# A change to a kernel

A Trainium2 kernel in raw Bass. Each change is traced through the code before it is run; then its result is given, and at the end why.

## The inputs

From the reference program:

~~~python
D_MODEL = 2048
BATCH = 1
SEQ = 256
DEPTH = 2
CHUNK = 64
Q_BLOCK = 128
N_MIXERS = 2
N_MLA_LAYERS = (DEPTH + 1) // 2
N_FOX_LAYERS = DEPTH // 2
MLA_HEADS = 16
MLA_Q_LORA = 512
MLA_KV_LORA = 512
MLA_NOPE_DIM = 128
MLA_ROPE_DIM = 64
MLA_V_DIM = 128
ROPE_THETA = 10000.0
FOX_HEADS = 16
FOX_HEAD_DIM = D_MODEL // FOX_HEADS
D_FF = -(-8 * D_MODEL // (3 * 256)) * 256
DEEPNORM_ALPHA = (2 * DEPTH) ** 0.25
DEEPNORM_BETA = (8 * DEPTH) ** -0.25
LN_EPS = 1e-5
RMS_EPS = 1e-6
kernel_name = "hybrid_mla_fox_deepnorm_adaln_trunk"
~~~

The reference program's inputs, by name, type and shape:

~~~text
x: float32 [1, 256, 2048]
c: float32 [1, 2048]
positions: int32 [1, 256]
ada_w: float32 [2, 2048, 12288]
ada_b: float32 [2, 12288]
ln1_g: float32 [2, 2048]
ln1_b: float32 [2, 2048]
ln2_g: float32 [2, 2048]
ln2_b: float32 [2, 2048]
ffn_w1: float32 [2, 2048, 5632]
ffn_w3: float32 [2, 2048, 5632]
ffn_w2: float32 [2, 5632, 2048]
mla_w_down: float32 [1, 2048, 1088]
mla_q_norm: float32 [1, 512]
mla_w_uq: float32 [1, 512, 3072]
mla_kv_norm: float32 [1, 512]
mla_w_uk: float32 [1, 512, 2048]
mla_w_uv: float32 [1, 512, 2048]
mla_w_o: float32 [1, 2048, 2048]
fox_w_in: float32 [1, 2048, 6160]
fox_b_f: float32 [1, 16]
fox_w_o: float32 [1, 2048, 2048]
~~~

## The kernel

This version passes the check below. Parts that the changes do not touch are left out, as marked.

~~~python
from contextlib import ExitStack
import numpy as np
import concourse.bass as bass
from concourse import mybir
F32 = mybir.dt.float32
F32R = mybir.dt.float32r
I32 = mybir.dt.int32
ALU = mybir.AluOpType
ACT = mybir.ActivationFunctionType
P = 128
D = 2048
S = 256
T = S // P
KC = D // P
# ... lines 15 to 33 left out
NB = 512
UC = 2
# ... lines 36 to 38 left out
MODS = 6
SH_A, SC_A, G_A, SH_F, SC_F, G_F = range(MODS)
FF_PASSES = [6, 5]
assert sum(FF_PASSES) * NB == D_FF
U_CHUNKS = max(FF_PASSES) * NB // P
# ... lines 44 to 52 left out
TICKS = H + 3
PAIRS = KC // UC
FIRST_OUT = 2 * PAIRS - 2
SPLIT = 4
# ... lines 57 to 62 left out
TWIN = 32
TOTAL = sum(PROJ) + 1 + 2 * (4 * PAIRS + 3 * D_FF // P * 4 // UC)
LAST_DOWN = TOTAL - 4 * FF_PASSES[-1] * 4 // UC
ADA_HEAD = 2 * KC
ADA_ORDER = ([(0, q, c) for c in range(KC) for q in (SC_A, SH_A)]
             + [(0, G_A, c) for c in range(KC)]
# ... lines 69 to 75 stand in the diff
ADA_LOW_UNTIL = 80
def ada_slots():
    slots = []
    for n in range(len(ADA_ORDER)):
        if n < ADA_HEAD:
            slots.append(n % 7)
        elif n < ADA_WIDE_UNTIL:
            slots.append((2, 0, 1, 7, 8)[(n - ADA_HEAD) % 5])
        elif n < ADA_GATE_UNTIL:
            slots.append((2, 0, 1)[(n - ADA_WIDE_UNTIL) % 3])
        elif n < ADA_LOW_UNTIL:
# ... lines 87 to 91 left out
def ada_loads(n):
    return sum(s == ADA_SLOT[n] for m, s in enumerate(ADA_SLOT[:n + 1]) if m != ADA_HEAD - 1)
def ada_slot_free(n):
    return max((m + 1 for m in range(n) if ADA_SLOT[m] == ADA_SLOT[n]), default=0)
def ada_last(slot):
    return 1 + max(n for n, s in enumerate(ADA_SLOT) if s == slot)
def ada_end(layer, part):
    return 1 + max(n for n, (l, q, c) in enumerate(ADA_ORDER) if (l, q) == (layer, part))
class Place:
    def __init__(self):
        self.unit = self.pe = self.block = self.turn = self.turn_act = self.step = self.ada = 0
# ... lines 103 to 105 left out
def tick_gaps(layer, i):
    if i < H - HG:
        return (1, 1, 0, 0) if layer == 0 else (2, 2, 2, 0)
    if i < TICKS - 1:
# ... lines 110 to 114 left out
def one_ada(i):
    return i % 4 == 2 and i < H
GATE_TICK = H // 2 + 1
def two_pi_parts():
    left, parts = 2 * np.pi, []
    for _ in range(4):
# ... lines 121 to 125 left out
def trunk(nc, A, rows, out):
    x_d = A["x"][0].rearrange("(t p) d -> p t d", p=P)
    out_d = out[0].rearrange("(t p) d -> p t d", p=P)
    base = -(-nc.sbuf_base // 32) * 32
    at = [base]
    def place_at(name, shape, dt, offset):
        return nc.alloc_sbuf_tensor_at(name, shape, dt, offset=offset)
    def new(name, shape, dt=F32):
        here = at[0]
        at[0] += -(-int(np.prod(shape[1:])) * 4 // 32) * 32
        return place_at(name, shape, dt, here)
    KB = 1024
    a0 = at[0]
    hT_hi = new("hT_hi", [P, KC, S], F32R)
    hT_lo = new("hT_lo", [P, KC, S], F32R)
# ... lines 141 to 145 left out
    b0 = at[0]
    at[0] += 48 * KB
# ... lines 148 to 165 left out
    uT_hi = place_at("uT_hi", [P, U_CHUNKS, S], F32R, b0)
    uT_lo = place_at("uT_lo", [P, U_CHUNKS, S], F32R, b0 + 24 * KB)
    sums = place_at("sums", [P, T, NB], F32, b0 + 44 * KB)
    assert 24 + 4 * FF_PASSES[-1] <= 44
    c0 = at[0]
# ... lines 171 to 178 left out
    silu_all = place_at("silu", [P, T, NB], F32, c0)
# ... lines 180 to 187 left out
    d0 = at[0]
    tmp = new("tmp", [P, 2, NB])
    rope_t = place_at("rope_t", [P, 4, T * HG * RH], F32, d0)
    ident = new("ident", [P, P])
# ... lines 192 to 204 left out
    spare = new("spare", [P, 1])
# ... lines 206 to 226 left out
    assert at[0] <= nc.sbuf_usable_end, (at[0], nc.sbuf_usable_end)
# ... lines 228 to 241 left out
    def silu_of(n, i):
        return sums if (n, i) == (0, 0) else silu_all
    def o_chunk(layer, h):
        if layer == 0 or h >= H - HG:
            return hT_hi[:, h, :], hT_lo[:, h, :]
        return early_o_hi[:, h, :], early_o_lo[:, h, :]
    with ExitStack() as ctx:
        ps = ctx.enter_context(nc.psum_tensor("ps", [P, 8, NB], F32))
        def sem(name):
            return ctx.enter_context(nc.semaphore(name))
# ... lines 252 to 270 left out
        ada_done = sem("ada_done")
# ... lines 272 to 278 left out
        units_used = sem("units_used")
        pair_read = [sem(f"pair_read{i}") for i in range(2)]
# ... lines 281 to 295 left out
        nmean_ready = sem("nmean_ready")
        norm_dve = sem("norm_dve")
        norm_act = sem("norm_act")
        xa_updated = sem("xa_updated")
        gate_row = sem("gate_row")
# ... lines 301 to 306 stand in the diff
        logf_ready = sem("logf_ready")
        logf_in = sem("logf_in")
        expf = sem("expf")
        qk_turned = sem("qk_turned")
        qp_turned = sem("qp_turned")
# ... lines 312 to 328 left out
        block = ctx.enter_context(nc.Block())
# ... lines 330 to 340 left out
        def ends(layer):
            return END if layer == LAYERS - 1 else SPLIT
# ... lines 343 to 345 left out
        def _(sp):
            pl = Place()
            sp.dma_start(c_bc[0:1, :], A["c"]).then_inc(c_in, 16)
            sp.dma_start(cols[:, :], A["cols"]).then_inc(cols_in, 16)
            sp.dma_start(pos_i[:, :], A["pos"]).then_inc(small_in, 16)
            sp.dma_start(inv[:, :], A["inv_freq"].partition_broadcast(P)).then_inc(small_in, 16)
            sp.dma_start(bf[:, :], A["fox_b_f"][0].partition_broadcast(P)).then_inc(small_in, 16)
            sp.dma_start(xa[:, :, :], x_d).then_inc(x_in, 16)
            for c in range(KC):
                if c >= DOWN_SLOTS:
                    sp.wait_ge(down_used, c - DOWN_SLOTS + 1)
                sp.dma_start(down_w[:, c % DOWN_SLOTS, :], A["mla_w_down"][0, c * P:(c + 1) * P, :]
                             ).then_inc(down_in[c % DOWN_SLOTS], 16)
            def load(source):
                s = pl.unit % RING
                if pl.unit >= RING:
                    sp.wait_ge(lo_ready, pl.unit - RING + 1)
                sp.dma_start(raw[:, s, 0:source.shape[-1]], source).then_inc(raw_in[s], 16)
                pl.unit += 1
            def load_ln(k, names, layer, wait, value):
                sp.wait_ge(wait, value)
                for j, name in enumerate(names):
                    sp.dma_start(ln_bc[:, j, :], A[name][layer].partition_broadcast(P)
                                 ).then_inc(ln_in, 16)
            def load_out(layer, w):
                for m in range(2 * PAIRS):
                    b, j = out_unit(m)
                    load(w[b * PAIRS + j])
                for n in range(2 * PAIRS, 4 * PAIRS):
                    if n == 2 * PAIRS + RING:
                        load_ln(2 * layer, ("ln1_g", "ln1_b"), layer, o_lo, H * (layer + 1))
                    load(w[n])
            def load_ffn(l):
                first = 0
# ... lines 380 to 393 stand in the diff
                        u_turned = pl.unit + 3
                    for b in range(4):
                        for j in range(4 * nb // UC):
                            if first > 0 and b == 1 and j == 0:
                                load_ln(2 * l + 1, ("ln2_g", "ln2_b"), l, units_used, u_turned)
                            load(A["ffn_w2"][l, b * (D_FF // P // UC) + 4 * first // UC + j])
                    first += nb
            sp.wait_ge(ada_in[ADA_SLOT[ADA_HEAD - 2]], 16 * ada_loads(ADA_HEAD - 2))
            for g in range(GROUPS):
                for b in range(2):
                    for j in range(2):
                        load(A["mla_w_uq"][0, (2 * g + b) * 2 + j])
                for name in ("mla_w_uk", "mla_w_uv"):
                    for j in range(2):
                        load(A[name][0, g * 2 + j])
            load_out(0, A["mla_w_o"][0])
            load_ffn(0)
            for g in range(GROUPS):
                for b in range(3):
                    for j in range(PAIRS):
                        load(A["fox_w_in"][0, (b * GROUPS + g) * PAIRS + j])
                    if g == 0 and b == 0:
                        load(A["fox_w_f"])
            load_out(1, A["fox_w_o"][0])
# ... lines 418 to 425 left out
        def _(pool):
            def load_ada(n):
                l, q, c = ADA_ORDER[n]
                if ada_slot_free(n):
                    pool.wait_ge(ada_done, ada_slot_free(n))
                if ADA_SLOT[n] >= 9:
                    pool.wait_ge(units_used, PROJ[0])
                elif ADA_SLOT[n] >= 7 and not ada_slot_free(n):
                    pool.wait_ge(down_used, KC)
                if n == ADA_HEAD - 1:
                    w = ada_buffer(n)
                    pool.dma_start(w[:, 0:D // 2], A["ada_w"][l, q, c, :, 0:D // 2]).then_inc(ada_first_half, 16)
                    pool.dma_start(w[:, D // 2:D], A["ada_w"][l, q, c, :, D // 2:D]).then_inc(ada_other_half, 16)
                else:
                    pool.dma_start(ada_buffer(n), A["ada_w"][l, q, c]).then_inc(ada_in[ADA_SLOT[n]], 16)
            for n in range(7):
                load_ada(n)
            nc.gpsimd.memset(ident[:, :], 0.0).then_inc(consts, 1)
# ... lines 444 to 448 left out
            nc.gpsimd.affine_select(out=ident[:, :], in_=ident[:, :], compare_op=ALU.not_equal,
                                    fill=1.0, base=0, pattern=[[-1, P]],
                                    channel_multiplier=1).then_inc(consts, 1)
            nc.gpsimd.affine_select(out=tri[:, 0:P], in_=tri[:, 0:P], compare_op=ALU.is_ge,
                                    fill=0.0, base=0, pattern=[[1, P]],
                                    channel_multiplier=-1).then_inc(consts, 1)
            for o in (0, 2 * P):
                nc.gpsimd.memset(mla_mask[0:CHUNK, o + CHUNK:o + P], MASKED).then_inc(consts, 1)
                nc.gpsimd.affine_select(out=fox_mask[:, o:o + P], in_=fox_mask[:, o:o + P],
                                        compare_op=ALU.is_ge, fill=MASKED, base=0,
                                        pattern=[[-1, P]], channel_multiplier=1).then_inc(consts, 1)
# ... lines 460 to 462 left out
        def _(act):
            pl = Place()
            def widths():
                for layer in range(LAYERS):
# ... lines 467 to 470 left out
                    for _ in range(4 * PAIRS):
                        yield UNIT
                    for _ in range(3 * D_FF // P * 4 // UC):
                        yield UNIT
            width = list(widths())
            def split():
                s, n = pl.unit % RING, width[pl.unit]
                act.wait_ge(raw_in[s], 16 * (pl.unit // RING + 1))
                if pl.unit >= TOTAL - STASH:
                    act.wait_ge(units_used, LAST_DOWN)
                elif pl.unit >= RING:
                    act.wait_ge(units_used, pl.unit - RING + 1)
# ... lines 483 to 492 left out
            def units(n):
                for _ in range(n):
                    pl.pe += 1
                    ahead()
            def free_pair(ins):
                ins.then_inc(pair_read[pl.block % 2], 1)
                pl.block += 1
            def evict(dst, scale=1.0):
                act.wait_ge(units_used, pl.pe)
# ... lines 502 to 506 left out
            def turn_affine(first):
                act.wait_ge(turned, pl.turn + 1)
                act.wait_ge(turned_out, pl.turn - 1)
                for c in range(UC):
                    i, o = (x[:, c * S:(c + 1) * S] for x in (ps[:, 4 + pl.turn % 2, :],
                                                              tmp[:, pl.turn % 2, :]))
                    n = first + c
                    ins = nc.scalar.activation(o, i, ACT.Identity, scale=gcol[:, 0, n:n + 1],
                                               bias=gcol[:, 1, n:n + 1])
                ins.then_inc(turned_act, 1)
                pl.turn += 1
                pl.turn_act += 1
            def half_affine(first, half):
                if half == 0:
                    act.wait_ge(turned, pl.turn + 1)
                    act.wait_ge(turned_out, pl.turn - 1)
                for c in range(UC * half, UC * (half + 1)):
                    i, o = (x[:, c * P:(c + 1) * P] for x in (ps[:, 4 + pl.turn % 2, :],
                                                              tmp[:, pl.turn % 2, :]))
                    n = first + c
                    ins = nc.scalar.activation(o, i, ACT.Identity, scale=gcol[:, 0, n:n + 1],
                                               bias=gcol[:, 1, n:n + 1])
                if half == 0:
                    ins.then_inc(act_split, 1)
                else:
                    ins.then_inc(turned_act, 1)
                    pl.turn += 1
                    pl.turn_act += 1
            def turn_plain(dst, chunk):
                act.wait_ge(turned, pl.turn + 1)
                nc.scalar.activation(flat(dst)[:, chunk * S:(chunk + UC) * S], ps[:, 4 + pl.turn % 2, :],
                                     ACT.Copy).then_inc(turned_act, 1)
                pl.turn += 1
                pl.turn_act += 1
# ... lines 541 to 553 left out
            def load_sqrt():
                nc.scalar.activation(spare[:, :], ident[:, 0:1], ACT.Sqrt)
# ... lines 556 to 559 left out
            def norm_turn(k):
# ... lines 561 to 565 left out
                half_affine(0, 0)
                half_affine(0, 1)
                half_affine(4, 0)
                half_affine(4, 1)
                split()
                normalise(k, 0, 2 * NB, D)
                deviation(k, 1)
                normalise(k, 1, NB, 2 * NB)
                half_affine(0, 0)
                half_affine(0, 1)
                normalise(k, 1, 2 * NB, D)
                half_affine(4, 0)
# ... lines 578 to 592 stand in the diff
                    split()
                deviation(3, 0)
                for n in range(OUT_PIECES):
                    normalise(3, 0, n * NB, (n + 1) * NB)
                pl.pe += END
                deviation(3, 1)
                act.wait_ge(nmean_ready, T * 3 + 2)
                nc.scalar.activation(diag, ident[:, :], ACT.Copy, scale=rstd[:, 1:2]).then_inc(diag_ready, 1)
# ... lines 601 to 627 left out
            def gate_out(layer, q):
                act.wait_ge(ada_done, ada_end(layer, q))
# ... lines 630 to 635 left out
            def attention(layer):
                rotary = layer == 0
                done = [GROUP_UNITS[layer]]
                def gap(n):
                    for _ in range(n):
# ... lines 641 to 650 left out
                def o_high(i):
                    act.wait_ge(pv_done, H * layer + i + 1)
                    if layer == 0 and i == H // 2:
                        act.wait_ge(ada_done, ada_last(7))
                    nc.scalar.activation(o_chunk(layer, i)[0], ps[:, 7, 0:S], ACT.Copy
                                         ).then_inc(o_hi, 1)
                for i in range(TICKS):
# ... lines 658 to 704 left out
                    if i == H:
                        act.wait_ge(ada_done, ada_last(2))
                        gate_in()
                o_high(H - 1)
                gap(gaps[3])
            def w_o():
# ... lines 711 to 720 stand in the diff
                            units(PAIRS)
                        act.wait_ge(units_used, pl.pe)
                        pair = pl.block % 2
                        act.wait_ge(pair_read[1 - pair], pair_uses(pl.block, 1 - pair))
                        for t in range(T):
# ... lines 726 to 737 stand in the diff
                    for b in range(2):
                        turn_plain(uT_hi, (nb - 1) * 4 + UC * b)
                    if n == 0:
                        gate_in()
                    units(4 * 4 * nb // UC - 2 - ends(l) * (n == len(FF_PASSES) - 1))
# ... lines 743 to 745 left out
            nc.scalar.activation(c_bc[0:1, :], c_bc[0:1, :], ACT.Silu).then_inc(c_active, 1)
# ... lines 747 to 755 left out
            for c in range(KC):
# ... lines 757 to 759 left out
                act.wait_ge(ada_done, 2 * c + 2)
# ... lines 761 to 807 left out
            units(PAIRS - SPLIT)
# ... lines 809 to 827 left out
        def _(dve):
            pl = Place()
            total = sum(PROJ) + 1 + 2 * (4 * PAIRS + 3 * D_FF // P * 4 // UC)
            def mark(ins):
                ins.then_inc(dve_step, 1)
                pl.step += 1
            def own():
                dve.wait_ge(dve_step, pl.step)
# ... lines 836 to 858 left out
            def units(n):
                for _ in range(n):
                    pl.pe += 1
                    ahead()
            def ada(n=1):
                for _ in range(n):
                    if pl.ada == len(ADA_ORDER):
                        return
                    l, q, c = ADA_ORDER[pl.ada]
                    q += l * MODS
                    w = ada_buffer(pl.ada)
                    if pl.ada == ADA_HEAD - 1:
                        dve.wait_ge(ada_first_half, 16)
                        nc.vector.tensor_tensor_reduce(w[:, 0:D // 2], w[:, 0:D // 2], c_bc[:, 0:D // 2], 1.0,
                                                       adab_col[:, q, c:c + 1], ALU.mult, ALU.add,
                                                       mod[:, q, c:c + 1]).then_inc(ada_half_done, 1)
                        dve.wait_ge(ada_other_half, 16)
                        dve.wait_ge(ada_half_done, 1)
                        nc.vector.tensor_tensor_reduce(w[:, D // 2:D], w[:, D // 2:D], c_bc[:, D // 2:D], 1.0,
                                                       mod[:, q, c:c + 1], ALU.mult, ALU.add,
                                                       mod[:, q, c:c + 1]).then_inc(ada_done, 1)
                        pl.ada += 1
                        continue
                    dve.wait_ge(ada_in[ADA_SLOT[pl.ada]], 16 * ada_loads(pl.ada))
                    nc.vector.tensor_tensor_reduce(w, w, c_bc[:, :], 1.0, adab_col[:, q, c:c + 1],
                                                   ALU.mult, ALU.add, mod[:, q, c:c + 1]
                                                   ).then_inc(ada_done, 1)
                    pl.ada += 1
            def units_with_ada(n, spare=0):
                for k in range(n):
                    units(1)
                    if pl.pe % 3 == 0 and k < n - spare:
                        ada()
            def turn_affine(first):
                dve.wait_ge(turned_act, pl.turn_act + 1)
                o = slice(first * S, (first + UC) * S)
                src = tmp[:, pl.turn % 2, :]
                chain(nc.vector.tensor_copy(flat(hT_hi)[:, o], src))
                nc.vector.tensor_tensor(flat(hT_lo)[:, o], src, flat(hT_hi)[:, o].bitcast(F32),
                                        ALU.subtract).then_inc(turned_out, 1)
                pl.turn += 1
                pl.turn_act += 1
            def half_affine(t, first, half):
                if half == 0:
                    dve.wait_ge(act_split, pl.halves + 1)
                    pl.halves += 1
                else:
                    dve.wait_ge(turned_act, pl.turn_act + 1)
                c = first + UC * half
                hi, lo = (x[:, c:c + UC, t * P:(t + 1) * P] for x in (hT_hi, hT_lo))
                src = tmp[:, pl.turn % 2, UC * half * P:UC * (half + 1) * P].rearrange(
                    "p (c s) -> p c s", c=UC)
                chain(nc.vector.tensor_copy(hi, src))
                ins = nc.vector.tensor_tensor(lo, src, hi.bitcast(F32), ALU.subtract)
                if half == 0:
                    ins.then_inc(h_split, 1)
                else:
                    ins.then_inc(turned_out, 1)
                    pl.turn += 1
                    pl.turn_act += 1
            def turn_plain(hi, lo, chunk):
                dve.wait_ge(turned_act, pl.turn_act + 1)
                o = slice(chunk * S, (chunk + UC) * S)
                nc.vector.tensor_tensor(flat(lo)[:, o], ps[:, 4 + pl.turn % 2, :],
                                        flat(hi)[:, o].bitcast(F32), ALU.subtract
                                        ).then_inc(turned_out, 1)
                pl.turn += 1
                pl.turn_act += 1
# ... lines 927 to 950 left out
            def residual(col, last, raw=False):
                dve.wait_ge(units_used, pl.pe)
# ... lines 953 to 958 left out
                ins.then_inc(pair_read[pair], 1)
                pl.block += 1
                dve.wait_ge(pair_read[pair], pair_uses(pl.block, pair))
                for t in range(T):
                    x = xa[:, t, col * NB:(col + 1) * NB]
                    mark(add_to(x, tmp[:, t, :], raw))
                if last:
                    own()
                    for t in range(T):
                        mark(nc.vector.bn_stats(stats[:, t, col * 6:(col + 1) * 6],
# ... lines 969 to 976 stand in the diff
                                              mod[:, q + sc, a:b], ALU.mult))
                chain(nc.vector.tensor_tensor(gcol[:, 1, a:b], ln_col[:, part + 1, layer, a:b],
                                              mod[:, q + sc, a:b], ALU.mult))
                return nc.vector.tensor_tensor(gcol[:, 1, a:b], gcol[:, 1, a:b], mod[:, q + sh, a:b],
                                               ALU.add)
            def weigh(t, col):
                pair = pl.block % 2
                return nc.vector.tensor_tensor(sums[:, t, :], ps[:, 2 * pair + t, :],
                                               gate[:, col * NB:(col + 1) * NB], ALU.mult)
            def add_up(k, t, col):
                mark(add_to(xa[:, t, col * NB:(col + 1) * NB], sums[:, t, :], k == 0))
# ... lines 988 to 1020 left out
            def second_half():
                dve.wait_ge(units_used, pl.pe)
                weigh(1, 3).then_inc(pair_read[pl.block % 2], 1)
                pl.block += 1
                dve.wait_ge(pair_read[1 - pl.block % 2], pair_uses(pl.block, 1 - pl.block % 2))
            def norm_turn(k, columns):
                if k == 0:
                    chain(affine_cols(*columns, 0, LATE_C))
                else:
                    chain(affine_cols(*columns))
                first_half(k)
                normalise(k, 0)
                split()
                half_affine(0, 0, 0)
                pl.pe += SPLIT
                second_half()
# ... lines 1037 to 1046 stand in the diff
                half_affine(1, 0, 0)
                half_affine(1, 0, 1)
                split()
                half_affine(1, 4, 0)
# ... lines 1051 to 1070 stand in the diff
                    units(1)
                    turn_affine(8 + UC * m)
                for t in range(T):
                    units(1)
                    scale_g(t, k)
                    own()
                    scale_b(t)
            def norm_out():
                for _ in range(STASH):
# ... lines 1080 to 1111 left out
            def scale_g(t, k):
                dve.wait_ge(ln_in, 32 * (k + 1))
                dve.wait_ge(norm_act, 4 * (k + 1))
                dve.wait_ge(norm_dve, T * (k + 1))
                ins = nc.vector.scalar_tensor_tensor(out=xa[:, t, :], in0=xa[:, t, :], scalar=ALPHA,
                                                     in1=ln_bc[:, 0, :], op0=ALU.mult, op1=ALU.mult)
                if t == T - 1:
                    ins.then_inc(xa_updated, 1)
                    dve.wait_ge(xa_updated, k + 1)
                else:
                    mark(ins)
# ... lines 1123 to 1153 left out
            def proj_done(layer, k):
                g, r = divmod(k, GROUP_UNITS[layer])
                if layer == 0:
                    pl.block += r % 2
                    if r == 5:
                        pair = pl.block % 2
                        dve.wait_ge(pair_read[1 - pair], pair_uses(pl.block - 1, 1 - pair))
                        dve.wait_ge(pair_read[pair], pair_uses(pl.block - 1, pair))
# ... lines 1162 to 1164 left out
            def attention(layer, scale, mask):
                done = [GROUP_UNITS[layer]]
                def gap(n):
                    for _ in range(n):
# ... lines 1169 to 1172 left out
                def o_low(i):
                    dve.wait_ge(o_hi, H * layer + i + 1)
                    if layer == 0 and i == H // 2:
                        dve.wait_ge(ada_done, ada_last(8))
# ... lines 1177 to 1179 left out
                for i in range(TICKS):
# ... lines 1181 to 1184 left out
                    if layer == 0 or pl.ada < ada_end(1, SH_F):
                        ada()
                    gap(gaps[0])
                    if 1 <= i <= H:
                        m = g - 1
                        dve.wait_ge(scored, m + 1)
                        for t, a, b in ((0, 0, P), (1, P, 3 * P)):
                            ins = nc.vector.tensor_tensor_reduce(
# ... lines 1193 to 1199 stand in the diff
                    if 1 <= i <= H:
                        m = g - 1
                        dve.wait_ge(exp_done, m + 1)
                        nc.vector.reciprocal(pinv[:, m % 2, :], psums[:, m % 2, :]).then_inc(inv_ready, 1)
                o_low(H - 1)
                gap(gaps[3])
                if layer == 0:
                    ada()
            def w_o(layer):
# ... lines 1209 to 1213 left out
                for k in range(PAIRS):
                    units(1)
                    if layer == 0 and k % 2 == 1:
                        ada()
                residual(2, True, layer == 0)
                for k in range(PAIRS - SPLIT):
                    units(1)
                    if layer == 0 and k == 0 and pl.ada < ADA_EARLY:
                        ada()
            def ffn(l):
                if l > 0:
                    units(PAIRS - SPLIT - T)
                for n, nb in enumerate(FF_PASSES):
# ... lines 1227 to 1238 stand in the diff
                            for b in range(2):
                                turn_plain(uT_hi, uT_lo, (i - 1) * 4 + UC * b)
                        if (l, n, i) == (0, 0, 0):
                            units(1)
                        else:
                            units_with_ada(PAIRS, 2)
                        dve.wait_ge(units_used, pl.pe)
                        pair = pl.block % 2
                        dve.wait_ge(pair_read[1 - pair], pair_uses(pl.block, 1 - pair))
                        for t in range(T):
                            ins = nc.vector.tensor_tensor(u[:, t, :], silu_of(n, i)[:, t, :],
                                                          ps[:, 2 * pair + t, :], ALU.mult)
                        ins.then_inc(pair_read[pair], 1)
                        pl.block += 1
                    units(2)
                    for b in range(2):
                        turn_plain(uT_hi, uT_lo, (nb - 1) * 4 + UC * b)
                    if n == 0:
                        pl.gate += 1
                    for j in range(3 + (not last)):
                        units_with_ada(4 * nb // UC - (2 if j == 0 else 0))
                        residual(j, last)
                    if last:
                        units_with_ada(4 * nb // UC - ends(l), 3)
# ... lines 1263 to 1270 left out
            ada(4)
# ... lines 1272 to 1293 left out
            ada(ADA_HEAD - 4)
# ... lines 1295 to 1316 left out
            for k in range(MLA_GROUP):
                units(1)
                proj_done(0, k)
                if k == MLA_GROUP - 1:
                    ada()
# ... lines 1322 to 1324 left out
            ada(max(0, ADA_EARLY - pl.ada))
            norm_turn(0, (0, 0, 0, SH_F, SC_F))
            ffn(0)
            ada(max(0, ada_end(1, SH_A) - pl.ada))
            norm_turn(1, (2, 0, 1, SH_A, SC_A))
            units(PAIRS - SPLIT - T)
# ... lines 1331 to 1333 left out
            dve.wait_ge(units_used, narrow + 1)
# ... lines 1335 to 1364 left out
            nc.vector.tensor_tensor(pick[:, :], ident[:, 0:H], ident[:, TWIN:TWIN + H], ALU.add)
            mark(nc.vector.tensor_scalar(cum[:, :], fox_mask[:, :], 0.0, None, ALU.mult))
            for k in range(FOX_F + 1, FOX_GROUP):
                units(1)
                if k % 4 == 3 and pl.ada < ada_end(1, SH_F):
                    ada()
# ... lines 1371 to 1388 left out
            ada(max(0, ada_end(1, SH_F) - pl.ada))
            norm_turn(2, (0, 1, 1, SH_F, SC_F))
            ffn(1)
            norm_out()
            assert pl.unit == total and pl.ada == len(ADA_ORDER)
        @block.tensor
        def _(pe):
# ... lines 1396 to 1399 left out
            def turn(tile, c0=0):
                bank_free()
                for c in range(UC):
                    for t in range(T):
                        o = c * S + t * P
                        ins = nc.tensor.transpose(ps[:, 4 + pl.turn % 2, o:o + P],
                                                  tile(t, c0 + c), ident[:, :])
                ins.then_inc(turned, 1)
                pl.turn += 1
            def unit(pair, width, parts, first, end):
                s = pl.unit % RING
                pe.wait_ge(hi_ready, pl.unit + 1)
                for c, (hi, lo) in enumerate(parts):
                    w_hi = whi[:, s, c * width:(c + 1) * width]
                    for a in (hi, lo):
                        for t in range(T):
                            nc.tensor.matmul(ps[:, 2 * pair + t, 0:width], a[:, t * P:(t + 1) * P],
                                             w_hi, start=(first and c == 0 and a is hi), stop=False)
                pe.wait_ge(lo_ready, pl.unit + 1)
                for c, (hi, lo) in enumerate(parts):
                    w_lo = wlo[:, s, c * width:(c + 1) * width]
                    for t in range(T):
                        ins = nc.tensor.matmul(ps[:, 2 * pair + t, 0:width], hi[:, t * P:(t + 1) * P],
                                               w_lo, start=False, stop=(end and c == UC - 1))
                ins.then_inc(units_used, 1)
                pl.unit += 1
# ... lines 1426 to 1434 left out
            def half_turn(t, first):
                bank_free()
                for c in range(4):
                    ins = nc.tensor.transpose(ps[:, 4 + pl.turn % 2, c * P:(c + 1) * P],
                                              xa[:, t, (first + c) * P:(first + c + 1) * P], ident[:, :])
                ins.then_inc(turned, 1)
                pl.turn += 1
            def split_end(units, norm):
                pair = pl.block % 2
                for t in range(T):
                    for k, parts in enumerate(units):
# ... lines 1446 to 1456 left out
                        if t == T - 1:
                            ins.then_inc(units_used, 1)
# ... lines 1459 to 1462 left out
            def pair_free(block):
                if block >= 2:
                    pe.wait_ge(pair_read[block % 2], pair_uses(block, block % 2))
            def product(j, chunks, hi, lo, width=NB):
                if j == 0:
                    pair_free(pl.block)
                unit(pl.block % 2, width,
                     [(hi[:, UC * j + c, :], lo[:, UC * j + c, :]) for c in range(UC)],
                     j == 0, UC * (j + 1) == chunks)
                if UC * (j + 1) == chunks:
                    pl.block += 1
            def norm_turn(k):
# ... lines 1475 to 1481 left out
                chunks = [[(hT_hi[:, UC * m + c, :], hT_lo[:, UC * m + c, :]) for c in range(UC)]
                          for m in range(SPLIT)]
# ... lines 1484 to 1486 left out
                def turn_second(m):
                    turn(lambda t, c: xa[:, t, c * P:(c + 1) * P], 8 + UC * m)
# ... lines 1489 to 1491 left out
                for m in range(SPLIT):
# ... lines 1493 to 1502 left out
                for m in range(SPLIT):
# ... lines 1504 to 1506 left out
                    part(n, pair, 1, chunks[m], True, False, False).then_inc(units_used, 1)
                    if m == 0:
                        pe.wait_ge(norm_act, 4 * k + 4)
                    if m < 2:
                        turn_second(m)
                    if m == 1:
                        low(3)
                pl.unit += SPLIT
                if k > 0:
                    for m in range(SPLIT, PAIRS):
                        if m < SPLIT + 2:
                            turn_second(m - 2)
                        pe.wait_ge(turned_out, first + m + 1)
                        product(m, KC, hT_hi, hT_lo)
                    return
# ... lines 1522 to 1535 stand in the diff
                if layer == 1:
                    product(r % PAIRS, KC, hT_hi, hT_lo)
                elif r < 4:
                    product(r % 2, LC, qlT_hi, qlT_lo, QB)
                else:
                    product(r % 2, LC, kvT_hi, kvT_lo)
# ... lines 1542 to 1548 left out
            def attention(layer, q_tile, qpe_tile, k_tile, v_tile):
                rotary = qpe_tile is not None
                done = [GROUP_UNITS[layer]]
                def gap(n):
                    for _ in range(n):
# ... lines 1554 to 1558 left out
                def evicted(h, n):
                    for pair in range(2):
                        pe.wait_ge(pair_read[pair], pair_uses(first_block + h // HG * blocks + n, pair))
                blocks = 4 if rotary else 3
                first_block = pl.block - blocks
                for i in range(TICKS):
                    gaps = tick_gaps(layer, i)
                    g = H * layer + i
                    if i < H:
# ... lines 1568 to 1572 left out
                        for n, tile in enumerate((q_tile, k_tile)):
                            for t in range(T):
                                o = n * S + t * P
                                ins = nc.tensor.transpose(ps[:, 4, o:o + P], tile(t, i), ident[:, :])
                        ins.then_inc(qk_turned, 1)
                    gap(gaps[0])
                    if rotary and i == GATE_TICK:
                        pe.wait_ge(ada_done, ada_end(0, G_A))
                        pe.wait_ge(o_lo, i - 3)
                        nc.tensor.transpose(ps[0:KC, 7, S:S + P], mod[:, G_A, :], ident[:, :]
                                            ).then_inc(gate_turned, 1)
                    if rotary and i < H and i % 2 == 0:
# ... lines 1585 to 1587 left out
                        for t in range(T):
                            ins = nc.tensor.transpose(ps[:, 7, S + t * P:S + (t + 1) * P],
                                                      qpe_tile(t, i), ident[:, :])
# ... lines 1591 to 1611 left out
                    if 2 <= i <= H + 1:
# ... lines 1613 to 1616 left out
                        for n in range(3):
                            ins = nc.tensor.transpose(ps[:, 6, n * P:(n + 1) * P],
                                                      p_sb[:, m % 2, n * P:(n + 1) * P], ident[:, :])
# ... lines 1620 to 1636 left out
            def w_o(layer):
# ... lines 1638 to 1641 left out
                for b in range(2):
                    pair_free(pl.block)
                    for j in range(PAIRS - SPLIT * b):
# ... lines 1645 to 1647 left out
                split_end(parts[PAIRS - SPLIT:], 2 * layer)
            def ffn(l):
                def turn_u():
                    pair = 1 - pl.block % 2
                    pe.wait_ge(pair_read[pair], pair_uses(pl.block, pair))
                    for b in range(2):
                        turn(lambda t, c: u[:, t, c * P:(c + 1) * P], UC * b)
                for n, nb in enumerate(FF_PASSES):
# ... lines 1656 to 1661 stand in the diff
                        if i > 0:
                            pair = pl.block % 2
                            pe.wait_ge(pair_read[pair], pair_uses(pl.block, pair))
                            for b in range(2):
                                turn(lambda t, c: u[:, t, c * P:(c + 1) * P], UC * b)
                        if (l, n, i) != (0, 0, 0):
                            for j in range(PAIRS):
                                product(j, KC, hT_hi, hT_lo)
                    for b in range(4):
                        count = 4 * nb // UC
                        end = ends(l) if n == len(FF_PASSES) - 1 and b == 3 else 0
                        for j in range(count - end):
                            if b == 0 and j == 0:
                                pe.wait_ge(turned_out, pl.turn)
                            if b == 0 and j == 2:
                                turn_u()
                                u_turned = pl.turn
                            if b == 0 and j == (4 * nb - 4) // UC:
                                pe.wait_ge(turned_out, u_turned)
                            product(j, 4 * nb, uT_hi, uT_lo)
                        if end:
                            split_end([[(uT_hi[:, UC * j + c, :], uT_lo[:, UC * j + c, :])
# ... lines 1684 to 1692 left out
            def turn_x(c):
                if c >= 2:
                    pe.wait_ge(h_ready, c - 1)
                for t in range(T):
                    ins = nc.tensor.transpose(ps[:, 4 + c % 2, t * P:(t + 1) * P],
                                              xa[:, t, c * P:(c + 1) * P], ident[:, :])
# ... lines 1699 to 1726 left out
            for k in range(MLA_GROUP):
# ... lines 1728 to 1733 left out
                if k == 4:
                    pe.wait_ge(q_roped, 1)
                    for twin in range(2):
                        for t in range(T):
                            o = twin * S + t * P
                            ins = nc.tensor.transpose(ps[:, 4 + pl.turn % 2, o:o + P],
                                                      kpe[:, t, twin, :], ident[:, :])
# ... lines 1741 to 1755 left out
            for c in range(KC):
                nc.tensor.matmul(o, f_weights(s)[:, c, :, :].rearrange("p a n -> p (a n)"), hT_hi[:, c, :], start=(c == 0), stop=False)
                ins = nc.tensor.matmul(o, f_weights(s)[:, c, :, :].rearrange("p a n -> p (a n)"), hT_lo[:, c, :], start=False,
                                       stop=(c == KC - 1))
            ins.then_inc(units_used, 1)
            pl.unit += 1
            for k in range(PAIRS, FOX_GROUP):
                projection(1, k)
                if k == FOX_F:
                    pe.wait_ge(f_done, 1)
                    bank_free()
                    for t in range(T):
                        ins = nc.tensor.transpose(ps[:, 4 + pl.turn % 2, t * 2 * H:(t + 1) * 2 * H],
                                                  f_row[:, t * P:(t + 1) * P], ident[0:2 * H, 0:2 * H])
# ... lines 1770 to 1802 left out
    units = w.reshape(l, k // (UC * P), UC, P, n // width, width).transpose(0, 4, 1, 3, 2, 5)
    return np.ascontiguousarray(units).reshape(l, -1, P, UC * width)
def columns(v):
    return v.reshape(-1, P).T
def kernel(**inputs):
# ... lines 1808 to 1834 left out
    A = {name: nc.dram_tensor(f"in_{name}", a.shape, mybir.dt.from_np(a.dtype),
# ... lines 1836 to 1841 left out
~~~

## The check

Each version is built for the chip and then run in the instruction-level simulator with its race detector on. The run must end, and the outputs must be finite and agree with the reference within bounds. A version can fail by a data race, a semaphore race, a deadlock, NaN or inf, wrong values, a read of memory that it has not written, or a refusal by the build. The simulator fills memory that was never written with NaN and refuses most reads of bytes that still belong to an earlier tile.

## Change 1, to the kernel above

~~~diff
--- before.py
+++ after.py
@@ -69,7 +69,8 @@
              + [(0, q, c) for c in range(KC) for q in (SC_F, SH_F)]
              + [(l, q, c) for l, q in ((0, G_F), (1, SC_A), (1, SH_A),
                                        (1, G_A), (1, SC_F), (1, SH_F), (1, G_F)) for c in range(KC)])
-LATE_C = KC - UC
+LATE_C = KC - 2 * UC
+THIRD = 3
 ADA_EARLY = ADA_HEAD + KC + 2 * LATE_C
 ADA_WIDE_UNTIL = 55
 ADA_GATE_UNTIL = 60
@@ -301,6 +302,7 @@
         gate_turned = sem("gate_turned")
         gate_turn_ready = sem("gate_turn_ready")
         late_cols = sem("late_cols")
+        third_silu = sem("third_silu")
         gate_copied = sem("gate_copied")
         q_roped = sem("q_roped")
         f_done = sem("f_done")
@@ -380,14 +382,15 @@
                 for nb in FF_PASSES:
                     for i in range(first, first + nb):
                         if (l, i) == (0, 0):
-                            for name in ("ffn_w1", "ffn_w3"):
+                            beside = [("ffn_w1", 0), ("ffn_w3", 0), ("ffn_w1", PAIRS)]
+                            for name, at in beside:
                                 for j in range(SPLIT):
-                                    load(A[name][l, j])
+                                    load(A[name][l, at + j])
                             for j in range(SPLIT, PAIRS):
-                                for name in ("ffn_w1", "ffn_w3"):
-                                    load(A[name][l, j])
+                                for name, at in beside:
+                                    load(A[name][l, at + j])
                             continue
-                        for name in ("ffn_w1", "ffn_w3"):
+                        for name in ("ffn_w3",) if (l, i) == (0, 1) else ("ffn_w1", "ffn_w3"):
                             for j in range(PAIRS):
                                 load(A[name][l, i * PAIRS + j])
                     if first > 0:
@@ -578,15 +581,21 @@
                 half_affine(4, 1)
                 split()
                 pl.pe += SPLIT
+                if k == 0:
+                    for m in range(2):
+                        units(1)
+                        turn_affine(8 + UC * m)
+                    units(14)
+                    act.wait_ge(late_cols, 1)
+                    turn_affine(LATE_C)
+                    units(3)
+                    act.wait_ge(late_cols, 2)
+                    turn_affine(LATE_C + UC)
+                    nc.scalar.activation(spare[:, :], ident[:, 0:1], ACT.Silu)
+                    return
                 for m in range(SPLIT):
                     units(1)
-                    if k > 0 or m < SPLIT - 1:
-                        turn_affine(8 + UC * m)
-                if k == 0:
-                    units(2 * SPLIT)
-                    act.wait_ge(late_cols, 1)
-                    turn_affine(LATE_C)
-                    nc.scalar.activation(spare[:, :], ident[:, 0:1], ACT.Silu)
+                    turn_affine(8 + UC * m)
             def norm_out():
                 load_sqrt()
                 for _ in range(STASH):
@@ -711,10 +720,23 @@
                 units(2 + 2 * PAIRS - SPLIT)
                 pl.block += 4
             def ffn(l):
-                units(PAIRS - SPLIT if l > 0 else PAIRS - SPLIT - 1)
+                units(PAIRS - SPLIT if l > 0 else 3)
                 for n, nb in enumerate(FF_PASSES):
                     for i in range(nb):
                         silu = silu_of(n, i)
+                        if (l, n, i) == (0, 0, 1):
+                            act.wait_ge(xa_updated, 1)
+                            act.wait_ge(units_used, pl.pe)
+                            for t in range(T):
+                                ins = nc.scalar.activation(silu[:, t, :], ps[:, 2 * THIRD + t, :], ACT.Silu)
+                            ins.then_inc(third_silu, 1)
+                            units(SPLIT)
+                            act.wait_ge(ada_done, max(ada_last(9), ada_last(10)))
+                            for b in range(2):
+                                turn_plain(uT_hi, UC * b)
+                            units(PAIRS - SPLIT)
+                            pl.block += 1
+                            continue
                         if (n, i) == (0, 1):
                             act.wait_ge(xa_updated, 2 * l + 1)
                         if (n, i) != (0, 0):
@@ -726,12 +748,10 @@
                             ins = nc.scalar.activation(silu[:, t, :], ps[:, 2 * pair + t, :], ACT.Silu)
                         free_pair(ins)
                         if i > 0:
-                            if l == 0:
-                                act.wait_ge(ada_done, max(ada_last(9), ada_last(10)))
                             for b in range(2):
                                 turn_plain(uT_hi, (i - 1) * 4 + UC * b)
-                        units(1 if (l, n, i) == (0, 0, 0) else PAIRS)
-                        if (n, i) == (0, nb - 2):
+                        units(2 if (l, n, i) == (0, 0, 0) else PAIRS)
+                        if (n, i) == (0, nb - 1):
                             gate_out(l, G_F)
                         pl.block += 1
                     units(2)
@@ -969,8 +989,8 @@
                                                 xa[:, t, col * NB:(col + 1) * NB]))
             def affine_cols(part, layer, to_layer, sh, sc, a=0, b=KC):
                 q = to_layer * MODS
-                if (to_layer, sc) == (0, SC_F) and b <= LATE_C:
-                    dve.wait_ge(ada_done, ADA_EARLY)
+                if (to_layer, sc) == (0, SC_F):
+                    dve.wait_ge(ada_done, ADA_HEAD + KC + 2 * b)
                 else:
                     dve.wait_ge(ada_done, max(ada_end(to_layer, sh), ada_end(to_layer, sc)))
                 chain(nc.vector.tensor_tensor(gcol[:, 0, a:b], ln_col[:, part, layer, a:b],
@@ -1037,10 +1057,10 @@
                 half_affine(0, 0, 1)
                 add_up(k, 1, 3)
                 half_affine(0, 4, 0)
+                half_affine(0, 4, 1)
                 own()
                 statistics(1, 3)
                 variance(1)
-                half_affine(0, 4, 1)
                 scales(k, 1)
                 normalise(k, 1)
                 split()
@@ -1051,20 +1071,26 @@
                 half_affine(1, 4, 1)
                 split()
                 if k == 0:
-                    for m in range(SPLIT - 1):
+                    def sums(pattern):
+                        for step in pattern:
+                            if step == "u":
+                                units(1)
+                            else:
+                                ada()
+                    for m in range(2):
                         units(1)
                         turn_affine(8 + UC * m)
+                    sums("uu" "ususu" "ususu")
+                    affine_cols(*columns, LATE_C, LATE_C + UC).then_inc(late_cols, 1)
+                    sums("ususu" "uus" "u")
+                    turn_affine(LATE_C)
+                    sums("us")
+                    affine_cols(*columns, LATE_C + UC, KC).then_inc(late_cols, 1)
                     units(2)
-                    ada()
-                    for _ in range(2 * UC - 1):
+                    turn_affine(LATE_C + UC)
+                    for t in range(T):
+                        scale_g(t, k)
                         units(1)
-                        ada()
-                    affine_cols(*columns, LATE_C, KC).then_inc(late_cols, 1)
-                    units(4)
-                    turn_affine(LATE_C)
-                    for t in range(T):
-                        units(1)
-                        scale_g(t, k)
                     units(1)
                     return
                 for m in range(SPLIT):
@@ -1193,7 +1219,7 @@
                                 p_sb[:, m % 2, a:b], ps[:, 5, a:b], mask[:, a:b], -scale,
                                 3.0e38, ALU.add, ALU.min, nmax[:, m % 2, t:t + 1])
                         ins.then_inc(masked, 1)
-                    if layer == 0 and i < TICKS - 1 or layer == 1 and one_ada(i) and pl.ada < ada_end(1, SH_F):
+                    if layer == 0 and i < TICKS - 1 and i not in (0, 2, 4) or layer == 1 and one_ada(i) and pl.ada < ada_end(1, SH_F):
                         ada()
                     gap(gaps[1])
                     gap(gaps[2])
@@ -1227,12 +1253,23 @@
                     last = n == len(FF_PASSES) - 1
                     for i in range(nb):
                         if (l, n, i) == (0, 0, 1):
+                            units(1)
                             own()
                             for t in range(T):
                                 units(2)
                                 scale_b(t)
-                            units_with_ada(PAIRS - 2 * T)
-                        elif (n, i) != (0, 0):
+                            for b in range(2):
+                                turn_plain(uT_hi, uT_lo, UC * b)
+                            units_with_ada(PAIRS - SPLIT, 2)
+                            dve.wait_ge(units_used, pl.pe)
+                            dve.wait_ge(third_silu, 1)
+                            for t in range(T):
+                                ins = nc.vector.tensor_tensor(u[:, t, :], silu_of(n, i)[:, t, :],
+                                                              ps[:, 2 * (pl.block % 2) + t, :], ALU.mult)
+                            ins.then_inc(pair_read[pl.block % 2], 1)
+                            pl.block += 1
+                            continue
+                        if (n, i) != (0, 0):
                             units_with_ada(PAIRS)
                         pl.block += 1
                         if i > 0:
@@ -1522,14 +1559,16 @@
                 def both(m):
                     return [(hT_hi[:, UC * m + c, :], hT_lo[:, UC * m + c, :]) for c in range(UC)]
                 pair_free(pl.block + 1)
-                for m in range(SPLIT):
-                    unit((pl.block + 1) % 2, NB, both(m), m == 0, False)
-                    if m < 2:
-                        turn_second(2 + m)
+                beside = (pl.block % 2, (pl.block + 1) % 2, THIRD)
+                for b in (1, 2):
+                    for m in range(SPLIT):
+                        unit(beside[b], NB, both(m), m == 0, False)
+                        if b == 1 and m < 2:
+                            turn_second(2 + m)
                 for m in range(SPLIT, PAIRS):
                     pe.wait_ge(turned_out, first + m + 1)
-                    unit(pl.block % 2, NB, both(m), False, m == PAIRS - 1)
-                    unit((pl.block + 1) % 2, NB, both(m), False, m == PAIRS - 1)
+                    for b in range(3):
+                        unit(beside[b], NB, both(m), False, m == PAIRS - 1)
                 pl.block += 2
             def projection(layer, k):
                 g, r = divmod(k, GROUP_UNITS[layer])
@@ -1656,6 +1695,12 @@
                     for i in range(nb):
                         if (n, i) == (0, 0):
                             norm_turn(2 * l)
+                        elif (l, n, i) == (0, 0, 1):
+                            for j in range(PAIRS):
+                                if j == SPLIT:
+                                    turn_u()
+                                product(j, KC, hT_hi, hT_lo)
+                            continue
                         else:
                             for j in range(PAIRS):
                                 product(j, KC, hT_hi, hT_lo)
~~~

### Trace

1. The hunks in order.
 - `LATE_C` goes from 14 to 12, `THIRD = 3` is added, and `ADA_EARLY` goes from 76 to 32+16+24 = 72.
 - New semaphore `third_silu`.
 - SP loads w1(0), w3(0) and w1(1) interleaved, then only w3 for i=1.
 - ACT `norm_turn(0)`: two late turns.
 - ACT `ffn`: a branch for (0,0,1) that reads banks 6 and 7. `gate_out` moves from i=4 to i=5.
 - DVE `affine_cols` waits on `ADA_HEAD + KC + 2 * b`.
 - DVE `half_affine(0, 4, 1)` moves up, and the k==0 tail is rewritten with patterns.
 - Three adas are dropped at ticks 0, 2 and 4.
 - DVE `ffn` gets a (0,0,1) branch.
 - PE gets three accumulators and a (0,0,1) branch with `turn_u`.

2. Unit order, SP against PE, counted from the first FFN unit. SP gives w1(0) as 0-3, w3(0) as 4-7, w1(1) as 8-11 at rows `PAIRS + j`, then triples 12-23, then w3(1) 24-31. PE runs `part` on 0-3, `for b in (1, 2)` on 4-11, `for b in range(3)` on 12-23, then eight products. The sources match. The total is 32, as before, so `TOTAL` holds. `at` in `load_ffn` is local and hides nothing that function uses.

3. Accumulators. `beside` is pairs p, 1-p and 3. Pair 3 is `ps[:, 6..7]`, 512 fp32 each, one bank per matmul. `first` is `m == 0`, and `end` comes at m=7. The Trainium skill (PSUM page) has the first flag clear only its own bank, so the three groups do not disturb one another.

4. Are banks 6 and 7 free at unit 8? Bank 7 held O, read by `o_high` and by the DVE subtraction behind `o_lo`. Bank 6 held transposed P. The w_o products use those chunks, so the PE must have taken `o_lo` for the last head. The wait itself is in left-out lines, as is the reader of `gate_turned`. SP also names `o_lo, H * (layer + 1)` for that point. The printed lines show nothing later reading the two banks.

5. ACT unit counts. Norm: 1+1+14+3 = 19. `units(3)` gives 22. Unit 21 is w1(0) j=7, so `units_used >= 22` is exactly right for silu. `units(2)` gives 24, and unit 23 is w1(1) j=7, which is right for the third silu. Then 4+4 gives 32.

6. DVE unit counts. 2, then "uu" 4, 7, 10; first late columns at 10. Then 13, 15, 16; `turn_affine(12)` at 16. "us" gives 17 and the second late columns. `units(2)` gives 19 and `turn_affine(14)`. The scale loop gives 21 and the last unit 22. `ffn` i=0 adds 1, giving 23, and unit 22 is w3(0) j=7, so the multiply is covered. Then 24, 26, 28, turns, 32. This agrees with ACT and PE.

7. Can the late turns deadlock? PE needs chunk 12 before unit 18 (m=6) and chunk 14 before unit 21 (m=7). ACT turns them at 16 and 19, DVE at 16 and 19. ACT waits for `late_cols` 1 with its splits at 16 while DVE issues it at 10. ACT waits for 2 at 19 while DVE issues it at 17, after an ACT run to 19 that does not depend on it. `turn_second(2)` and `(3)` are issued after units 4 and 5, needing only chunks 8 and 10 out. No cycle is visible.

8. Ada counts. 32 + 1 before attention; ticks give 19+15, plus 1 at the end: 68. w_o adds four: 72, equal to `ADA_EARLY`. With b=12 the wait is 48+24 = 72. The pattern's first four "s" give 76 = 48+28 for b=14. The next four ("ususu" 2, "uus" 1, "us" 1) give 80 = 48+32 for b=16. The order pairs SC_F and SH_F by column, so each prefix covers its columns.

9. Do the dropped adas starve a waiter in attention? `GATE_TICK` is 9 and PE waits for 48. After ticks 0-8 DVE has 33+18-3 = 48, and tick 9 opens with another. `ada_last(7)` is 51 and `ada_last(8)` 52 from the wide pattern. Head 8 leaves no earlier than tick 11, since `TICKS` leaves three ticks behind the head; before tick 11 DVE has 33+22-3 = 52. `ada_last(2)` is 59, wanted at tick 16, where the count is 62. All are met, with small margins. Slots past 60 are left out; the names bound slots 9 and 10 below 80.

10. ACT waits `max(ada_last(9), ada_last(10))` before the first `turn_plain`. DVE has issued 80 by then. The wait was removed for later i, where the semaphore can only be higher.

11. `gate_out(0, G_F)` wants 96. i=1 gives 0 or 1; i=2..5 has 64 units, about 21 multiples of three, less at most four in the spare tails. So at least 17 are issued on DVE without needing ACT past that point. 80+17 covers 96. `gate_in` still follows it.

12. Blocks. With B the w1(0) block: PE +2, +1; ACT +1, +1, +1; DVE +1, +1, +1. All are at B+3. w3(1) runs in pair p behind `pair_free(B+2)`, which needs ACT's silu read. DVE multiplies from `2 * (pl.block % 2)` with block B+2, pair p. `turn_u` waits on pair 1-p, the first multiply. At i=2 ACT waits on pair p through B+3, the second multiply, so `silu_all` is free. `pair_uses` is left out; its uses fit one increment per block.

13. Does parity matter later? Blocks after this are shifted by one. Printed code takes the pair from `pl.block % 2` or `pair_uses`. The bank of the narrow f product is left out.

14. `u` reuse: DVE performs both `turn_plain` before writing u(1), each behind `turned_act`, hence behind the transposes. `silu_all` is written after `xa_updated` 1, which DVE raises before unit 21. `third_silu` orders the multiply after ACT's write. DVE takes one PSUM input there, so it is legal.

15. Is `scale_g` early? It overwrites `xa` that the transposes read, but follows `turn_affine(LATE_C + UC)`, whose `turned_act` wait comes after the last transpose. `own()` before `scale_b` remains.

16. Moved `half_affine(0, 4, 1)`: its PE transpose is already complete for half 0, and ACT issues half 1 right after half 0, before `deviation(k, 1)`. No dependence on the statistics. The local `def sums` hides the buffer only inside `norm_turn`; `weigh` and `add_up` keep the outer one.

17. Weighing. Unit, ada, turn and block counts close exactly on all engines. The riskiest new access is the third accumulator in banks 6 and 7; its read is closed by `act.wait_ge(units_used, pl.pe)` at 24 and its result by `dve.wait_ge(third_silu, 1)`. The rest of the risk lies in unseen parity or bank users. A pass is expected.

Verdict before the run: it passes the check (chance of passing: 77 in 100).

### Result

The version passed the check.

## Why change 1 passed

A near version deadlocked:

~~~text
DeadlockException: Deadlock detected!
simulate(): machine quiescent with 52 timeline(s) still parked — deadlock:
  core 0 I-11126: parked on SemWait { wait: SyncWait { sync_type: semaphore, id: 141, ant_name: Some("hi_ready"), wait_mode: sem_ge_imm, wait_value: Some(150), wait_reg: None }, receive_overhead_ns: 29 }
  core 0 I-111
~~~

From that version to this one:

~~~diff
--- before.py
+++ after.py
@@ -752,5 +752,5 @@
                                 turn_plain(uT_hi, (i - 1) * 4 + UC * b)
                         units(2 if (l, n, i) == (0, 0, 0) else PAIRS)
-                        if (n, i) == (0, nb - 2):
+                        if (n, i) == (0, nb - 1):
                             gate_out(l, G_F)
                         pl.block += 1
~~~

The tightest place is ACT's `gate_out(l, G_F)`, which opens with `act.wait_ge(ada_done, ada_end(layer, q))`. For layer 0 that value is 32 + 16 + 32 + 16 = 96. DVE leaves the norm with 80. Afterwards `units_with_ada` adds one only where `pl.pe % 3 == 0` and outside the spare tail. The new i=1 branch has only `units_with_ada(PAIRS - SPLIT, 2)`, so fewer sums come early.

With 64 units before the FFN (inferred: eight per group, four groups, 32 for w_o), i=1 gives 1, then i=2, 3 and 4 give 4, 5 and 5: 95 by unit 144. The 96th sum comes at 147. In the near version ACT waits for 96 after the units of i=4, so it splits nothing further. The message shows a wait for `hi_ready` 150, six past 144. Likely ACT had split 149, and DVE or PE needed the next before DVE could reach 147: a cycle.

`if (n, i) == (0, nb - 1):` moves the wait behind the units of i=5, whose own sums bring the count to 99. The same base gives the old kernel 97 by i=4, since its i=1 yielded three. The rule comes from the code; the message confirms the stall.

On a chip. No chip run of this version is shown, and a pass in the simulator leaves that open.

The trace in hindsight. The forecast was right. Step 11 decided it: from 80, the 64 units of i=2..5 hold at least 21 multiples of three, and four tails cost at most four, so at least 97 against 96. It did not test i=4, where the margin fails, and step 17 named the third accumulator as riskiest instead. Steps 4 and 13 rested on left-out waits and bank users. Step 9 rested on a guess about when head 8 leaves and on slots past 60. Step 12 left `pair_uses` unseen. The pass closes these doubts for the simulator.

To carry over. When a change thins out background work that one engine interleaves with its units, recount that work at every wait on its counter, and check that the producer can reach the needed count with only the units the waiting engine has already split.
